# A change to a kernel

A Trainium2 kernel in raw Bass. Each change is traced through the code before it is run; then its result is given, and at the end why.

## The inputs

From the reference program:

~~~python
D_MODEL = 1024
BATCH = 1
SEQ = 256
DEPTH = 2
D_FF = 2816
NORM_EPS = 1e-6
LRU_WIDTH = 512
LRU_HEADS = 8
LRU_HEAD_DIM = LRU_WIDTH // LRU_HEADS
LRU_CONV_WIDTH = 4
LRU_C = 8.0
MLA_HEADS = 8
QK_NOPE_DIM = 64
QK_ROPE_DIM = 32
V_HEAD_DIM = 64
Q_LORA_RANK = 384
KV_LORA_RANK = 256
ROPE_THETA = 10000.0
Q_BLOCK = 128
CONV_CH = 512
CONV_WIDTH = 31
N_BRANCH = 3
IN_A = 2 * LRU_WIDTH
IN_B = Q_LORA_RANK + KV_LORA_RANK + QK_ROPE_DIM
IN_C = 2 * CONV_CH
IN_G = N_BRANCH * D_MODEL
D_IN = IN_A + IN_B + IN_C + IN_G
MAX_POS_OFFSET = 4096
N_HEADS = 16
HEAD_DIM = 64
ATTN_WIDTH = N_HEADS * HEAD_DIM
DILATED_PATTERNS = ((128, 1), (512, 4), (2048, 16))
N_GROUPS = len(DILATED_PATTERNS)
FOX_Q_BLOCK = 128
ROT_DIM = HEAD_DIM // 4
ROPE_THETA_2 = 500000.0
D_FF_2 = -(-8 * D_MODEL // (3 * 256)) * 256
RMS_EPS = 1e-6
NEG_INF = -1e30
N_MIXERS = 2
N_A_LAYERS = (DEPTH + 1) // 2
N_B_LAYERS = DEPTH // 2
_drawn_inputs = setup_inputs
def setup_inputs(seed=0):
    out = dict(first_inputs(seed))
    for name, value in second_inputs(seed + 1).items():
        if name != "x":
            out[name + "_2"] = value
    return out
def setup_inputs(seed=0):
    import zlib
    import numpy as np
    out = dict(_drawn_inputs(seed))
    spreads = {}
    factors = {'ffn1_norm': 3.658,
     'mix_norm': 2.968,
     'lru_b_gate': 8.0,
     'q_norm': 8.0,
     'kv_norm': 8.0,
     'conv_ln_g': 3.847,
     'conv_ln_b': 3.898,
     'ffn2_norm': 4.258,
     'a_norm_2': 6.989,
     'b_norm_2': 6.551,
     'ffn_norm_2': 2.667,
     'final_norm_2': 2.667}
    for name, (base, spread) in spreads.items():
        noise = np.random.default_rng([zlib.crc32(name.encode()), seed]).standard_normal(out[name].shape)
        drawn = base * np.exp(spread * noise) if base else spread * noise
        out[name] = __import__('jax').numpy.asarray(drawn.astype(out[name].dtype))
    for name, factor in factors.items():
        out[name] = (out[name] * factor).astype(out[name].dtype)
    return out
~~~

## The kernel

This version passes the check below. Parts that the changes do not touch are left out, as marked.

~~~python
from contextlib import ExitStack
import numpy as np
import concourse.bass as bass
from concourse import mybir
F32, F32R, BF16, I32 = mybir.dt.float32, mybir.dt.float32r, mybir.dt.bfloat16, mybir.dt.int32
ACT, ALU = mybir.ActivationFunctionType, mybir.AluOpType
AX = mybir.AxisListType.X
P = 128
S, D, DEPTH = 256, 1024, 2
RB = S // P
KT = D // P
FF = 2816
UNITS = FF // 256
W = 512
SLOT = 2048
LRU, CONV, TAPS, LTAPS = 512, 512, 31, 4
QR, KVR, NOPE, ROPE, VD, MH = 384, 256, 64, 32, 64, 8
QK = NOPE + ROPE
HD, NH, GROUPS, ROT = 64, 16, 3, 16
CONV_DVE = 3
EPS = 1e-6
# ... lines 22 to 94 left out
KEYS = ("slot", "turn", "thi", "tdve", "tact", "x", "norm", "gain", "ffn", "unit", "udve", "uact", "mix", "head")
# ... lines 96 to 99 left out
        self.ffn_scale, self.layer = ffn_scale, layer
        self.first, self.final = first, final
        self.next, self.early = None, False
        self.by_residue = self.loads_final_gain = False
        self.slot, self.unit, self.udve, self.uact = at["slot"], at["unit"], at["udve"], at["uact"]
        self.turn, self.thi, self.tdve, self.tact = at["turn"], at["thi"], at["tdve"], at["tact"]
        self.x, self.norm, self.gain, self.ffn, self.mix, self.head = (at[k] for k in ("x", "norm", "gain", "ffn", "mix", "head"))
        self.ring, self.third = at["slot"] % 3, at["slot"] // 3
def bases():
    assert all(COUNTS[p].get("turn", 0) % 2 == 0 for p in COUNTS)
    at, phases = dict.fromkeys(KEYS, 0), []
# ... lines 111 to 115 left out
    for (before, b), (p, after) in zip(phases, phases[1:]):
        after.by_residue = p == "dil"
# ... lines 118 to 127 left out
CON = {}
for _n, _c in (("ident", P), ("invf", ROPE // 2), ("upper", P), ("mask_s", 2 * P), ("mask_d", RB * W), ("dcos", RB * ROT // 2), ("dsin", RB * ROT // 2)):
    CON[_n] = (sum(c for _, c in CON.values()), _c)
FIRST = CON["upper"][0]
NCON = sum(c for _, c in CON.values())
CHUNKS = [("pb0", W), ("pb1", QR + KVR + ROPE - W), ("g00", W), ("g01", W), ("g10", W), ("g11", W), ("g20", W), ("g21", W),
          ("y20", W), ("y21", W)]
def program(nc, w_stream, gains, vecs, gate_w, chunks, b_f, fins, consts, x_in, positions, out):
    ctx = ExitStack()
    with ctx:
        def sb(name, shape, dt=F32):
            return ctx.enter_context(nc.sbuf_tensor(name, shape, dt))
        def sem(name):
            return ctx.enter_context(nc.semaphore(name))
        raw = sb("raw", [P, 3, SLOT])
        whi = sb("whi", [P, 3, SLOT], F32R)
        wlo = sb("wlo", [P, 3, SLOT], F32R)
# ... lines 145 to 149 left out
        con = sb("con", [P, NCON])
        identb = sb("identb", [P, P], BF16)
        maskb = sb("maskb", [P, 2 * P + RB * W], BF16)
        ones = sb("ones", [P, P])
        mean_w = sb("mean_w", [P, P])
        vec = sb("vec", [P, NVEC])
        gain, gain_f = sb("gain", [P, KT]), sb("gain_f", [P, KT])
        small = sb("small", [P, 256])
        arena = sb("arena", [P, 22600])
# ... lines 159 to 163 left out
        ident = con_("ident")
# ... lines 165 to 168 left out
        ss, rs, rs8, ss4, rs4 = sm(2), sm(2), sm(2), sm(4), sm(4)
        mhalf, lsc, lexp, lt = sm(8), sm(4), sm(4), sm(20)
        negmax, den, rden = sm(32), sm(32), sm(32)
        posf, bf_bc = sm(2), sm(NH)
        rs_res, rs_f, ss8, ss_f = sm(2), sm(2), sm(8), sm(4)
        posi = sb("posi", [P, RB], I32)
        mcos, msin = sb("mcos", [P, RB, ROPE // 2]), sb("msin", [P, RB, ROPE // 2])
        ang = sb("ang", [P, 4, RB * ROPE // 2])
# ... lines 177 to 203 left out
        junk = arena[:, o_junk:o_junk + D]
        f_sg, f_h = region(o_mla, RB, 256), region(o_mla + 512, RB, 256)
        gfin = arena[:, o_g:o_g + D]
# ... lines 207 to 213 left out
        d_x = region(16384, RB, D)
# ... lines 215 to 219 left out
        x_o = region(15616, RB, D)
        x_lf = region(17664, 6, RB * NH)
        rscr = [region(o_junk + 256 * n, RB, MH, 16) for n in range(4)]
        loaded = [sem(f"loaded{r}") for r in range(3)]
        hi_done, lo_done, slot_used = sem("hi_done"), sem("lo_done"), sem("slot_used")
        turned, thi, tdve, tact = sem("turned"), sem("turn_hi"), sem("turn_dve"), sem("turn_act")
        x_done, ss_done, r_done = sem("x_done"), sem("ss_done"), sem("r_done")
        silu_done, h_row, ffn_out = sem("silu_done"), sem("h_row_done"), sem("ffn_out_in_psum")
        udve, uact = sem("unit_out_dve"), sem("unit_out_act")
# ... lines 229 to 235 stand in the diff
        pv_done, o_done, item_out = sem("pv_done"), sem("o_row_done"), sem("dil_item_out")
        rs_turned, rs_moved = sem("rs_by_residue_in_psum"), sem("rs_by_residue")
        gain_made, xg_done = sem("combined_gain"), sem("x_times_final_gain")
        lat_row, lat_ss, lat_r = sem("latent_row"), sem("latent_ss"), sem("latent_r")
        lam_dve, lam_act = sem("lambda_dve"), sem("lambda_act")
        pads, xpad_in, xa_done, gates_in, gates_out = sem("pads"), sem("xpad_in"), sem("xa_done"), sem("gates_in_psum"), sem("gates_out")
        tanh_done, sqrt_done, ya_f, ya_hi, ya_lo = (sem(n) for n in ("tanh_done", "sqrt_done", "ya_row", "ya_hi", "ya_lo"))
        sig_out, conv_done, mean_in, cent_done, sq_done, var_in, vare_done, rstd_done, cnorm_done, csilu_done, yc_hi, yc_lo = (
            sem(n) for n in ("glu_sig", "conv_done", "mean_in_psum", "centred", "sq_done", "var_in_psum", "var_eps",
                             "rstd_done", "conv_normed", "conv_silu", "yc_hi", "yc_lo"))
        rope_q, rope_k, conv_pool = sem("rope_q"), sem("rope_k"), sem("conv_pool")
        ix_done, scan_done = sem("i_times_x"), sem("scan_done")
        g_row_in, g_sig = sem("gate_row"), sem("gate_sig")
        merged_done = sem("merged_done")
        rot_done, fox_act, fox_dve, fox_pe, fox_ones = sem("rot_done"), sem("fox_act"), sem("fox_dve"), sem("fox_c_in_psum"), sem("fox_ones")
        stored, pool_waits = sem("stored"), sem("pool_waits")
        phases, _ = bases()
# ... lines 253 to 256 left out
        def run_phases(eng, phase):
            for p, b in phases:
                phase(p, b)
        def ring(b, i):
            return (b.ring + i) % 3
        def third(b, i):
            return b.third + (b.ring + i) // 3
        def product_in(eng, b, units, name):
            eng.wait_ge(slot_used, b.slot + units.slots_upto(name))
        def unit_products(eng, b, j):
            eng.wait_ge(slot_used, b.slot + (2 if isinstance(j, int) and j == 0 else j * 3 + 1))
        def gate_up(b, j):
            if isinstance(j, int) and j == 0:
# ... lines 270 to 276 stand in the diff
            if groups == 1:
                return psum[:, bank0 + h % 2, rb * P:rb * P + n]
            if rb == 0:
                return psum[:, {4: 4, 6: 5}[bank0], 0:n]
            first_bank = {4: 2, 6: 6}[bank0]
# ... lines 282 to 303 left out
        def dil_tiles(u, group):
            pair_, t, g = dil_chunks(u)[group[0]]
            first = "qk".index(t) * GROUPS + g
            return d_T[pair_ % 3][:, first:first + len(group)], [dil_chunks(u)[n][1] for n in group]
        def dil_out(tile):
            return (braT[:, 0, tile], braT[:, 1, tile]) if tile < 4 else (latT[:, 0, tile - 4], latT[:, 1, tile - 4])
        def over(ap, n):
# ... lines 311 to 321 stand in the diff
            sp.dma_start(gain_f[:], gains[sum("gain" in COUNTS[p] for p, _ in phases)]).then_inc(rest_in, 16)
            def load(b, i, more=0):
                sp.wait_ge(lo_done, b.slot + more + (i + 1))
                src = w_stream[bass.ds(b.slot + more + (i + 3), 1)].rearrange("a p n -> (a p) n")
                sp.dma_start(raw[:, ring(b, i)], src).then_inc(loaded[ring(b, i)], 16)
            def next_gain(b):
                sp.wait_ge(tdve, b.tdve + 4)
                src = gains[bass.ds(b.gain + 1, 1)].rearrange("a p n -> (a p) n")
                sp.dma_start(gain[:], src).then_inc(gain_in, 16)
            def ffn(b):
                for i in range(8):
                    load(b, i)
                if not b.final:
                    next_gain(b)
                if b.first:
                    sp.wait_ge(x_done, b.x + 4)
                    sp.dma_start(vec[:], vecs[bass.ds(b.layer, 1)].rearrange("a p n -> (a p) n")).then_inc(vec_in, 16)
                    sp.dma_start(arena[:, o_mla + 5120:o_mla + 6144],
                                 gate_w[bass.ds(b.layer, 1)].rearrange("a p n -> (a p) n")).then_inc(gw_in, 16)
                if b.loads_final_gain:
                    sp.wait_ge(x_done, b.x + 4)
                    sp.dma_start(gfin, fins[1 if b.final else 0].partition_broadcast(P)).then_inc(fin_in, 16)
                with sp.Fori(0, UNITS - 4 if b.final else UNITS - 3) as j:
                    for i in range(8, 11):
                        load(b, i, more=j * 3)
                load(b, 3 * UNITS - 4 if b.final else 3 * UNITS - 1)
            def mix(b):
                chunk_at = (0, 1, 2, 12, 14, 20, 22, 24, 26, 29)
                for i in range(COUNTS["mix"]["slot"]):
                    for c in range(len(CHUNKS)):
                        if chunk_at[c] == i:
                            if c >= 3:
                                sp.wait_ge(bias_used, b.mix * len(CHUNKS) + (c - 2))
                            cols = CHUNKS[c][1]
                            src = chunks[bass.ds(b.mix * len(CHUNKS) + c, 1), 0:cols].rearrange("a n -> (a n)")
                            sp.dma_start(bias[:, c % 3, 0:cols], src.partition_broadcast(P)).then_inc(bias_in[c % 3], 16)
# ... lines 358 to 360 left out
            def heads_mixer(p):
                def run(b):
                    for i in range(COUNTS[p]["slot"]):
                        if i == 8:
                            next_gain(b)
# ... lines 366 to 382 stand in the diff
                    if b.by_residue:
                        act.wait_ge(gain_made, 1)
                for n in (2 * half, 2 * half + 1):
                    act.wait_ge(turned, b.turn + n + 1)
                    for i in range(2):
                        ins = act.activation(in_order(b, xTh[:, 2 * n + i]), by_token(b, tbank(n)[:, i * S:(i + 1) * S]), ACT.Copy,
                                             scale=gain[:, 2 * n + i:2 * n + i + 1])
                    ins.then_inc(thi, 1)
            def squares(b):
                act.wait_ge(x_done, b.x + 4)
                for rb in range(RB):
                    act.activation(junk, x[:, rb], ACT.Square, accum_out=ss[:, rb:rb + 1]).then_inc(ss_done, 1)
# ... lines 395 to 412 left out
            def attention(b, heads, h0, groups, p_rows, p_cols, tail=lambda h: None):
                lag = buffers(groups)
                def turned_out(h):
# ... lines 416 to 418 left out
                    if groups == 1:
                        act.activation(p_cols[h % 2], psum[:, 6 + h % 2, 0:3 * P], ACT.Copy).then_inc(pt_act, 1)
                    else:
                        act.activation(p_cols[h % 2][:, 0:groups * P], turned_p(groups, h, 0), ACT.Copy).then_inc(pt_act, 1)
                for h in range(h0, h0 + heads):
                    for rb in range(RB):
# ... lines 425 to 427 left out
                        signal(act.activation(p_rows[h % 2][rb], scores(groups, h, rb), ACT.Exp, bias=negmax[:, 2 * h + rb:2 * h + rb + 1],
                                              accum_out=den[:, rb * NH + h:rb * NH + h + 1]), exp_done, groups, rb)
                        if rb == (0 if groups > 1 else 1) and h >= h0 + lag:
                            turned_out(h - lag)
                for h in range(h0 + heads - lag, h0 + heads):
                    turned_out(h)
                    tail(h)
            def unit_wait(b, plan, name):
# ... lines 436 to 442 stand in the diff
                split(b, 1)
                def silu(j):
                    unit_products(act, b, j)
                    for rb in range(RB):
                        act.activation(f_sg[:, rb], gate_up(b, j)[:, rb, 0:256], ACT.Silu, scale=rs[:, rb:rb + 1]).then_inc(silu_done, 1)
                def h_hi(j):
                    for rb in range(RB):
                        act.wait_ge(turned, b.turn + j * 2 + (5 + rb))
                        act.activation(h_of(b, j, 0)[:, :, rb * P:(rb + 1) * P], psum[:, 6 + rb, 0:256].rearrange("p (t s) -> p t s", s=P),
                                       ACT.Copy).then_inc(thi, 1)
                def unit(j, ahead=3):
                    split(b, -1, more=j * 3, thirds=j)
                    h_hi(j - 1)
                    split(b, 0, more=j * 3, thirds=j)
                    silu(j)
                    if ahead == 3:
# ... lines 459 to 464 stand in the diff
                if not b.final:
                    split(b, 3 * UNITS - 2)
                h_hi(UNITS - 1)
                if b.next and b.next.by_residue:
                    act.wait_ge(x_done, b.next.x + 2)
                    half_squares(0, 0)
                next_norm(b)
                if not b.final:
                    split(b, 3 * UNITS - 1)
# ... lines 474 to 476 left out
            def mix(b):
# ... lines 478 to 610 left out
            def dil(b):
# ... lines 612 to 640 left out
                def exp(i):
# ... lines 642 to 644 left out
                    act.activation(d_p[i % 2], psum[:, 4 + i % 2], ACT.Exp, bias=negmax[:, i:i + 1],
                                   accum_out=den[:, i:i + 1]).then_inc(exp_done, 1)
# ... lines 647 to 692 left out
            def fox(b):
# ... lines 694 to 709 left out
                def heads_out(t, dst, half):
                    for n in range(4 * half, 4 * half + 4, 2):
                        act.wait_ge(turned, b.turn + plan.place(f"{t}{n}") + 1)
                        act.activation(dst[0:HD + 2, 2 * n:2 * n + 2], tbank(plan.place(f"{t}{n}"))[0:HD + 2].rearrange("p (t s) -> p t s", s=S),
                                       ACT.Copy).then_inc(tact, 1)
                for t, row, dst, scale in (("q", x_q, x_qT, rs8), ("k", x_k, x_kT, rs)):
                    for n in range(2):
# ... lines 717 to 722 left out
                        if t == "q" and n == 0:
# ... lines 724 to 726 left out
                            act.activation(x_k[:, :, :, HD], c, ACT.Copy, scale=-1.0).then_inc(fox_act, 1)
# ... lines 728 to 730 left out
                upto(12)
                first_o = lambda n: hi_turns(b, plan, f"o{n}", xTh[:, 2 * n:2 * n + 2], at_=4 + n)
                attention(b, NH, 0, 1, x_p, x_pt, tail=lambda h: first_o(h - (NH - 2)))
                upto(13)
                for n in range(2, 4):
                    hi_turns(b, plan, f"o{n}", xTh[:, 2 * n:2 * n + 2])
# ... lines 737 to 749 stand in the diff
            def split(b, i, more=0):
# ... lines 751 to 756 stand in the diff
                    for i in range(2):
                        t = 2 * n + i
                        ins = STT(in_order(b, xTl[:, t]), by_token(b, tbank(n)[:, i * S:(i + 1) * S]), gain[:, t:t + 1],
                                  in_order(b, xTh[:, t].bitcast(F32)), ALU.mult, ALU.subtract)
                    ins.then_inc(tdve, 1)
            def lo_turns(b, plan, name, lo, hi, gains_=None, at_=None):
# ... lines 763 to 765 left out
                if gains_ is None:
                    TT(lo, src[:, 0:tiles * S].rearrange("p (t s) -> p t s", s=S), hi.bitcast(F32), ALU.subtract).then_inc(tdve, 1)
# ... lines 768 to 792 left out
            def residual(u0, scale, ready, quarters):
                for c, rb in quarters:
                    ready(c, rb)
                    xs = x[:, rb, c * W:(c + 1) * W]
                    STT(xs, pair(u0 + c)[:, rb], scale, xs, ALU.mult, ALU.add).then_inc(x_done, 1)
            def times_final_gain(c):
                dve.drain()
                for rb in range(RB):
                    cols = slice(c * W, (c + 1) * W)
# ... lines 802 to 805 left out
            def attention(b, heads, h0, groups, p_cols, o_rows, more=lambda h: None):
# ... lines 807 to 814 left out
                def o_out(h):
# ... lines 816 to 820 left out
                    for rb in range(RB):
                        scale = rden[:, rb * NH + h - 7:rb * NH + h + 1].unsqueeze(2).to_broadcast([P, 8, 64])
# ... lines 823 to 825 left out
                for h in range(h0, h0 + heads):
# ... lines 827 to 832 left out
                    more(h)
                    if h - output_lag(groups) >= h0 and (h - output_lag(groups) - h0) % 8 == 7:
                        o_out(h - output_lag(groups))
                for h in range(h0 + heads - lag, h0 + heads):
                    turned_out(h)
                more(h0 + heads)
                o_out(h0 + heads - 1)
            def unit_wait(b, plan, name):
# ... lines 841 to 847 stand in the diff
                def h_rows(j):
                    for rb in range(RB):
                        dve.wait_ge(silu_done, b.ffn * (2 * UNITS) + j * 2 + (rb + 1))
                        ins = STT(f_h[:, rb], gate_up(b, j)[:, rb, 256:512], rs[:, rb:rb + 1], f_sg[:, rb], ALU.mult, ALU.mult)
                    ins.then_inc(h_row, 1)
                def h_lo(j):
                    for rb in range(RB):
                        dve.wait_ge(thi, b.thi + j * 2 + (5 + rb))
                        rows = slice(rb * P, (rb + 1) * P)
                        TT(h_of(b, j, 1)[:, :, rows], psum[:, 6 + rb, 0:256].rearrange("p (t s) -> p t s", s=P),
                           h_of(b, j, 0)[:, :, rows].bitcast(F32), ALU.subtract).then_inc(tdve, 1)
                def unit(j, ahead=3):
                    split(b, -1, more=j * 3)
                    h_lo(j - 1)
                    split(b, 0, more=j * 3)
                    h_rows(j)
                    if ahead == 3:
                        split(b, 1, more=j * 3)
                h_rows(0)
                with dve.Fori(1, UNITS - 1) as j:
                    unit(j)
                unit(UNITS - 1, ahead=2)
                h_lo(UNITS - 1)
                if not b.final:
                    split(b, 3 * UNITS - 2)
                def ready(c, rb):
# ... lines 874 to 880 stand in the diff
                    times_final_gain(0)
                next_norm(b)
                residual(0, b.ffn_scale, ready, ((1, 0), (1, 1)))
                if b.next and b.next.by_residue:
                    times_final_gain(1)
                if not b.final:
                    split(b, 3 * UNITS - 1)
            def mix(b):
                plan, units, M = Order(MIX_TURNS), Order(MIX_UNITS), b.mix
# ... lines 890 to 927 left out
                def merge(n):
# ... lines 929 to 933 left out
                    cols, g, y = slice(c * W, (c + 1) * W), g_row[:, c], pair(units.place(name))
# ... lines 935 to 1071 left out
            def out_proj(b, units, upto):
                last = units.slots_upto("wo1") - 1
                ready = lambda c, rb: product_in(dve, b, units, f"wo{c}")
# ... lines 1075 to 1079 left out
            def dil(b):
# ... lines 1081 to 1171 left out
                def ready(c, rb):
                    dve.wait_ge(slot_used, b.slot + k + 3 + c)
                def normed_residual(c):
                    for rb in range(RB):
                        ready(c, rb)
                        cols = slice(c * W, (c + 1) * W)
# ... lines 1178 to 1183 left out
            def fox(b):
# ... lines 1185 to 1218 left out
                def more(h):
# ... lines 1220 to 1227 left out
                last = units.slots_upto("wo1") - 1
                def ready(c, rb):
                    dve.wait_ge(slot_used, b.slot + last + c)
                upto(last - 1)
                residual(units.place("wo0"), 1.0, ready, ((0, 0), (0, 1)))
                next_norm(b)
# ... lines 1234 to 1251 stand in the diff
            TS, TT = pool.tensor_scalar, pool.tensor_tensor
            def wait(what, count):
                pool.wait_ge(what, count)
                pool.sem_inc(pool_waits, 1)
            def rms(b):
                wait(ss_done, b.norm * 2 + 2)
                TS(rs, ss, 1.0 / D, EPS, ALU.mult, ALU.add)
                pool.drain()
                TT(rs, rs, mhalf[:, 0:2], ALU.pow)
                pool.drain()
                TS(rs8, rs, HD ** -0.5, None, ALU.mult).then_inc(r_done, 1)
            def double_rms(b):
                wait(ss_done, b.norm * 2 + 2)
# ... lines 1265 to 1278 left out
                TT(rs, rs, rs_f, ALU.mult).then_inc(r_done, 1)
            def rotate(x1, x2, cos, sin, t):
                TT(t[0], x1, cos, ALU.mult)
                TT(t[1], x2, sin, ALU.mult)
                TT(t[2], x2, cos, ALU.mult)
                TT(t[3], x1, sin, ALU.mult)
                pool.drain()
                TT(x1, t[0], t[1], ALU.subtract)
# ... lines 1287 to 1292 stand in the diff
                rms(b)
                wait(lat_row, M + 1)
                t = [ang[:, n].rearrange("p (r n) -> p r n", r=RB) for n in range(4)]
                kpe = pb[:, :, QR + KVR:]
                rotate(kpe[:, :, 0:16], kpe[:, :, 16:32], mcos[:], msin[:], t)
                wait(lat_ss, M + 1)
                TS(rs4[:, 0:2], ss4[:, 0:2], 1.0 / QR, EPS, ALU.mult, ALU.add)
                TS(rs4[:, 2:4], ss4[:, 2:4], 1.0 / KVR, EPS, ALU.mult, ALU.add)
# ... lines 1301 to 1303 left out
                TS(rs4[:, 0:2], rs4[:, 0:2], QK ** -0.5, None, ALU.mult).then_inc(lat_r, 1)
                wait(gates_out, M * 2 + 2)
                TT(gi, gi, xa, ALU.mult).then_inc(ix_done, 1)
                wait(turned, b.turn + (plan.place("val1") + 1))
# ... lines 1308 to 1310 left out
                wait(uact, b.uact + units.upto("uq1", "act"))
# ... lines 1312 to 1330 left out
            def dil(b):
# ... lines 1332 to 1343 left out
            def fox(b):
# ... lines 1345 to 1369 left out
            for op, sign in ((ALU.is_gt, 1.0), (ALU.is_lt, -1.0)):
# ... lines 1371 to 1373 left out
                TT(ang[:, 0], ang[:, 0], ang[:, 2], ALU.add)
            pool.drain()
            TS(ang[:, 0], ang[:, 0], 3.1415925, -3.1415925, ALU.min, ALU.max)
            pool.drain()
            TS(ang[:, 1], ang[:, 0], 0.0, None, ALU.max)
            TS(ang[:, 2], ang[:, 0], 0.0, None, ALU.min)
            pool.drain()
# ... lines 1381 to 1398 stand in the diff
                        for k, (s, w) in enumerate(((hi, whi), (hi, wlo), (lo, whi))):
                            ins = pe.matmul(dst(rb), s(kt)[:, rows], w[:, r, at_:at_ + cols],
                                            start=start and n == 0 and k == 0, stop=stop and n == len(kts) - 1 and k == 2)
                return ins
            def norm_turn(b, n):
                pe.wait_ge(x_done, b.x + (2 if n < 2 else 4))
                if n >= 2 or b.early:
# ... lines 1406 to 1414 left out
            def x_ready(b):
                def ready(kt):
# ... lines 1417 to 1424 left out
            def ffn(b):
                if not b.early:
                    norm_turns(b)
                def up(i, half, ready=never, more=0, j=1):
                    ins = use(b, i, [(4 * half + k, k * W) for k in range(4)], W, xh, xl, ready, lambda rb: gate_up(b, j)[:, rb],
                              half == 0, half == 1, more=more)
                    ins.then_inc(slot_used, 1)
                def down_block(i, j, c, rb, more=0, start=False, stop=False):
                    pe.wait_ge(tdve, b.tdve + j * 2 + 6)
                    pe.wait_ge(lo_done, b.slot + more + (i + 1))
                    r, rows = ring(b, i), slice(rb * P, (rb + 1) * P)
                    hh, hl = h_of(b, j, 0), h_of(b, j, 1)
                    for t in range(2):
                        for k, (s, w) in enumerate(((hh, whi), (hh, wlo), (hl, whi))):
# ... lines 1439 to 1450 stand in the diff
                        pe.wait_ge(tdve, b.tdve + j * 2 + (3 + rb))
                        for t in range(2):
                            ins = pe.transpose(psum[:, 6 + rb, t * P:(t + 1) * P], f_h[:, rb, t * P:(t + 1) * P], ident)
                        ins.then_inc(turned, 1)
                def unit(j, first=False):
                    if not first:
                        pe.wait_ge(h_row, b.ffn * UNITS + j)
                    up(-1, 0, more=j * 3)
                    if first:
                        pe.wait_ge(h_row, b.ffn * UNITS + j)
                    turn_h(j - 1)
                    up(0, 1, more=j * 3)
                    down(1, j - 1, more=j * 3, first=first)
                def last_units():
                    j = UNITS - 1
                    pe.wait_ge(h_row, b.ffn * UNITS + j)
                    up(3 * j - 1, 0)
# ... lines 1468 to 1473 stand in the diff
                    turn_h(j)
                    down_block(before, j - 1, 1, 0)
                    down_block(last, j, 0, 0, stop=True).then_inc(ffn_out, 1)
                    down_block(last, j, 0, 1, stop=True).then_inc(ffn_out, 1)
                    down_block(before, j - 1, 1, 1).then_inc(slot_used, 1)
                    norm_turns(b.next)
                    down_block(last, j, 1, 0, stop=True).then_inc(ffn_out, 1)
                    down_block(last, j, 1, 1, stop=True).then_inc(slot_used, 1)
# ... lines 1482 to 1495 stand in the diff
                if t >= 2:
                    before = plan.names[t - 2]
                    if plan.kind[before] == "act":
                        pe.wait_ge(tact, b.tact + plan.upto(before, "act"))
                    else:
                        pe.wait_ge(tdve, b.tdve + plan.upto(before, "split", "dve"))
                for col, rows in parts:
                    ins = pe.transpose(dst[0:rows.shape[1], col:col + P], rows, ident)
# ... lines 1504 to 1510 left out
            def unit_free(b, units, name):
                u = units.place(name)
                if u >= 2:
                    before = units.names[u - 2]
                    if units.kind[before] == "act":
                        pe.wait_ge(uact, b.uact + units.upto(before, "act"))
                    elif units.kind[before] == "dve":
                        pe.wait_ge(udve, b.udve + units.upto(before, "dve"))
# ... lines 1519 to 1527 left out
            def attention(b, heads, h0, groups, p_rows, p_cols, q_of, k_of, masks, v_of, before_pv=lambda: None):
                lag = buffers(groups)
                def qk(h, rb):
# ... lines 1531 to 1534 left out
                    for g0 in range(0, groups, per):
                        gs = range(g0, min(g0 + per, groups))
                        cols = slice(g0 * keys, (gs[-1] + 1) * keys)
# ... lines 1538 to 1593 left out
            def mix(b):
# ... lines 1595 to 1598 left out
                ready = x_ready(b)
# ... lines 1600 to 1699 left out
            def out_proj(b, plan, units, t, i, between):
                def ready(kt):
# ... lines 1702 to 1705 left out
            def dil(b):
# ... lines 1707 to 1840 left out
            def fox(b):
# ... lines 1842 to 1879 left out
                def out(c, k):
                    u = units.place(f"wo{c}")
                    def ready(kt):
# ... lines 1883 to 1903 left out
def weight_slots(a):
# ... lines 1905 to 1908 left out
    def ffn(w1, w2):
        def up(j):
            gu = np.concatenate([w1[:, 256 * j:256 * (j + 1)], w1[:, FF + 256 * j:FF + 256 * (j + 1)]], axis=1)
            yield from unit(gu, 0, W)
        def down(j):
            yield tiles_of(w2, (2 * j, 2 * j + 1), 0, D)
        yield from up(0)
        for j in range(1, UNITS):
            yield from up(j)
            yield from down(j - 1)
        yield from down(UNITS - 1)
    def mix(n):
# ... lines 1921 to 1933 left out
        yield from unit(ukv, 0, D, per=2)
# ... lines 1935 to 1962 left out
def shape_constants():
    i = np.arange(P)
    con = np.zeros((P, NCON), np.float32)
# ... lines 1966 to 1985 left out
def kernel(**inputs):
# ... lines 1987 to 1997 left out
    gains = np.stack([columns(v) for v in norms])
# ... lines 1999 to 2042 left out
~~~

## The check

Each version is built for the chip and then run in the instruction-level simulator with its race detector on. The run must end, and the outputs must be finite and agree with the reference within bounds. A version can fail by a data race, a semaphore race, a deadlock, NaN or inf, wrong values, a read of memory that it has not written, or a refusal by the build. The simulator fills memory that was never written with NaN and refuses most reads of bytes that still belong to an earlier tile.

## Change 1, to the kernel above

~~~diff
--- before.py
+++ after.py
@@ -229,7 +229,10 @@
         gain_in, vec_in, gw_in, fin_in = sem("gain_in"), sem("vec_in"), sem("gate_w_in"), sem("final_gain_in")
         bias_in = [sem(f"bias_in{r}") for r in range(3)]
         bias_used = sem("bias_used")
-        pos_in, con_in, x_loaded, rest_in = sem("positions_in"), sem("first_constants_in"), sem("x_in"), sem("other_constants_in")
+        pos_in, con_in, rest_in = sem("positions_in"), sem("first_constants_in"), sem("other_constants_in")
+        x_loaded = [sem(f"x_in{c}") for c in range(2)]
+        piece_in, piece_hi, piece_lo = [sem(f"first_piece_in{n}") for n in range(4)], sem("first_piece_hi"), sem("first_piece_lo")
+        out_act, out_dve = sem("out_quarter_act"), sem("out_quarter_dve")
         masks_done, trig_act, trig_pool = sem("masks_done"), sem("trig_act"), sem("trig_pool")
         s_in, max_done, exp_done, p_turned = sem("scores_in_psum"), sem("max_done"), sem("exp_done"), sem("p_turned")
         pt_act, pt_dve = sem("pt_out_act"), sem("pt_out_dve")
@@ -270,7 +273,7 @@
                 return pair(1 if b.final else 0)
             return psum[:, 4:6]
         def h_of(b, j, part):
-            t0 = 2 if b.next and isinstance(j, int) and j == UNITS - 1 else 0
+            t0 = 2 if isinstance(j, int) and j == UNITS - 1 else 0
             return braT[:, part, t0:t0 + 2]
         def place(groups, bank0, h, rb):
             n = groups * (rb + 1) * P
@@ -311,11 +314,17 @@
             return ap.unsqueeze(1).to_broadcast([ap.shape[0], n, ap.shape[1]])
         @block.sync
         def _(sp):
-            sp.dma_start(posi[:], positions).then_inc(pos_in, 16)
+            def x_half(c):
+                sp.dma_start(x[:, :, c * W:(c + 1) * W], x_in.rearrange("(r p) c -> p r c", p=P)[:, :, c * W:(c + 1) * W]).then_inc(x_loaded[c], 16)
+            def first_piece(n):
+                sp.dma_start(raw[:, 0, n * W:(n + 1) * W], w_stream[0, :, n * W:(n + 1) * W]).then_inc(piece_in[n], 16)
             sp.dma_start(con[:, 0:FIRST], consts[:, 0:FIRST]).then_inc(con_in, 16)
-            sp.dma_start(x[:], x_in.rearrange("(r p) c -> p r c", p=P)).then_inc(x_loaded, 16)
-            sp.dma_start(gain[:], gains[0]).then_inc(gain_in, 16)
-            for s in range(3):
+            x_half(0)
+            first_piece(0)
+            x_half(1)
+            for n in range(1, 4):
+                first_piece(n)
+            for s in range(1, 3):
                 sp.dma_start(raw[:, s], w_stream[s]).then_inc(loaded[s], 16)
             sp.dma_start(con[:, FIRST:], consts[:, FIRST:]).then_inc(rest_in, 16)
             sp.dma_start(bf_bc, b_f.partition_broadcast(P)).then_inc(rest_in, 16)
@@ -366,17 +375,25 @@
                         load(b, i)
                 return run
             run_phases(sp, lambda p, b: {"ffn": ffn, "mix": mix, "dil": heads_mixer("dil"), "fox": heads_mixer("fox"), "fin": lambda b: None}[p](b))
-            sp.wait_ge(x_done, phases[-1][1].x + 8)
-            sp.dma_start(out.rearrange("(r p) c -> p r c", p=P), x[:]).then_inc(stored, 16)
-            sp.wait_ge(stored, 16)
+            for rb in range(RB):
+                sp.wait_ge(out_dve, rb + 1)
+                sp.dma_start(out[rb * P:(rb + 1) * P, W:], x[:, rb, W:]).then_inc(stored, 16)
+            sp.wait_ge(stored, 16 * 2 * RB)
         @block.scalar
         def _(act):
             def split(b, i, more=0, thirds=0):
                 r = ring(b, i + 2)
-                act.wait_ge(loaded[r], (third(b, i + 2) + thirds) * 16 + 16)
+                act.wait_ge(loaded[r], (third(b, i + 2) + thirds - (ring(b, i + 2) == 0)) * 16 + 16)
                 if not (i == 0 and isinstance(more, int)):
                     act.wait_ge(slot_used, b.slot + more + i)
                 act.activation(whi[:, r], raw[:, r], ACT.Copy).then_inc(hi_done, 1)
+            def first_hi(n):
+                act.wait_ge(piece_in[n], 16)
+                ins = act.activation(whi[:, 0, n * W:(n + 1) * W], raw[:, 0, n * W:(n + 1) * W], ACT.Copy)
+                if n == 3:
+                    ins.then_inc(hi_done, 1)
+                else:
+                    ins.then_inc(piece_hi, 1)
             def norm_hi(b, half):
                 if half == 0:
                     act.wait_ge(gain_in, b.gain * 16 + 16)
@@ -436,7 +453,12 @@
                 product_in(act, b, plan, name)
             def ffn(b):
                 if not b.early:
+                    first_hi(0)
                     norm_hi(b, 0)
+                    for n in range(1, 4):
+                        first_hi(n)
+                    act.wait_ge(loaded[1], 16)
+                    act.activation(whi[:, 1], raw[:, 1], ACT.Copy).then_inc(hi_done, 1)
                 norm_hi(b, 1)
                 squares(b)
                 split(b, 0)
@@ -459,6 +481,10 @@
                         split(b, 1, more=j * 3, thirds=j)
                 act.wait_ge(r_done, b.norm + 1)
                 silu(0)
+                if not b.early:
+                    act.wait_ge(trig_pool, 1)
+                    act.activation(msin[:], ang[:, 0].rearrange("p (r n) -> p r n", r=RB), ACT.Sin)
+                    act.activation(mcos[:], ang[:, 1].rearrange("p (r n) -> p r n", r=RB), ACT.Sin).then_inc(trig_act, 1)
                 with act.Fori(1, UNITS - 1) as j:
                     unit(j)
                 unit(UNITS - 1, ahead=2)
@@ -737,13 +763,29 @@
                 upto(COUNTS["fox"]["slot"] - 2)
                 next_norm(b)
                 upto(COUNTS["fox"]["slot"] - 1)
-            act.wait_ge(trig_pool, 1)
-            act.activation(msin[:], ang[:, 0].rearrange("p (r n) -> p r n", r=RB), ACT.Sin)
-            act.activation(mcos[:], ang[:, 1].rearrange("p (r n) -> p r n", r=RB), ACT.Sin).then_inc(trig_act, 1)
-            for s in range(2):
-                act.wait_ge(loaded[s], 16)
-                act.activation(whi[:, s], raw[:, s], ACT.Copy).then_inc(hi_done, 1)
-            run_phases(act, lambda p, b: {"ffn": ffn, "mix": mix, "dil": dil, "fox": fox, "fin": squares}[p](b))
+            def fin(b):
+                def square(rb, c):
+                    act.wait_ge(x_done, b.x + 2 * rb + c + 1)
+                    n = 2 * rb + c
+                    ins = act.activation(junk[:, 0:W], x[:, rb, c * W:(c + 1) * W], ACT.Square, accum_out=ss8[:, n:n + 1])
+                    if c:
+                        ins.then_inc(ss_done, 1)
+                    act.drain()
+                def out_left(rb):
+                    act.wait_ge(r_done, b.norm + rb + 1)
+                    act.wait_ge(xg_done, 4 + 2 * rb + 2)
+                    act.activation(x[:, rb, 0:W], d_x[:, rb, 0:W], ACT.Copy, scale=rs[:, rb:rb + 1]).then_inc(out_act, 1)
+                    act.wait_ge(out_act, rb + 1)
+                    act.dma_start(out[rb * P:(rb + 1) * P, 0:W], x[:, rb, 0:W]).then_inc(stored, 16)
+                square(0, 0)
+                square(0, 1)
+                square(1, 0)
+                out_left(0)
+                square(1, 1)
+                out_left(1)
+            act.dma_start(posi[:], positions).then_inc(pos_in, 16)
+            act.dma_start(gain[:], gains[0]).then_inc(gain_in, 16)
+            run_phases(act, lambda p, b: {"ffn": ffn, "mix": mix, "dil": dil, "fox": fox, "fin": fin}[p](b))
         @block.vector
         def _(dve):
             TS, TT, STT = dve.tensor_scalar, dve.tensor_tensor, dve.scalar_tensor_tensor
@@ -751,6 +793,14 @@
                 r = ring(b, i + 2)
                 dve.wait_ge(hi_done, b.slot + more + (i + 3))
                 TT(wlo[:, r], raw[:, r], whi[:, r].bitcast(F32), ALU.subtract).then_inc(lo_done, 1)
+            def first_lo(n):
+                if n == 3:
+                    dve.wait_ge(hi_done, 1)
+                else:
+                    dve.wait_ge(piece_hi, n + 1)
+                cols = slice(n * W, (n + 1) * W)
+                ins = TT(wlo[:, 0, cols], raw[:, 0, cols], whi[:, 0, cols].bitcast(F32), ALU.subtract)
+                ins.then_inc(lo_done if n == 3 else piece_lo, 1)
             def norm_lo(b, half):
                 for n in (2 * half, 2 * half + 1):
                     dve.wait_ge(thi, b.thi + (n + 1))
@@ -841,7 +891,14 @@
                 product_in(dve, b, plan, name)
             def ffn(b):
                 if not b.early:
+                    first_lo(0)
                     norm_lo(b, 0)
+                    dve.wait_ge(x_loaded[1], 16)
+                    dve.sem_inc(x_done, 2)
+                    for n in range(1, 4):
+                        first_lo(n)
+                    dve.wait_ge(hi_done, 2)
+                    TT(wlo[:, 1], raw[:, 1], whi[:, 1].bitcast(F32), ALU.subtract).then_inc(lo_done, 1)
                 norm_lo(b, 1)
                 split(b, 0)
                 split(b, 1)
@@ -874,7 +931,20 @@
                     if c == 1 and rb == 1:
                         dve.wait_ge(slot_used, b.slot + 3 * UNITS)
                     else:
-                        dve.wait_ge(ffn_out, b.ffn * 3 + (2 * c + rb + 1))
+                        dve.wait_ge(ffn_out, b.ffn * 3 + (2 * c + rb + 1 if b.next else 2 * rb + c + 1))
+                def last_rows(c, rb):
+                    dve.drain()
+                    cols = slice(c * W, (c + 1) * W)
+                    TT(d_x[:, rb, cols], x[:, rb, cols], gfin[:, cols], ALU.mult).then_inc(xg_done, 1)
+                if not b.next:
+                    dve.wait_ge(fin_in, 32)
+                    residual(0, b.ffn_scale, ready, ((0, 0), (1, 0)))
+                    last_rows(0, 0)
+                    last_rows(1, 0)
+                    for c in range(2):
+                        residual(0, b.ffn_scale, ready, ((c, 1),))
+                        last_rows(c, 1)
+                    return
                 residual(0, b.ffn_scale, ready, ((0, 0), (0, 1)))
                 if b.next and b.next.by_residue:
                     dve.wait_ge(fin_in, 16)
@@ -1234,18 +1304,14 @@
                 residual(units.place("wo0"), 1.0, ready, ((1, 0), (1, 1)))
                 upto(last)
             def fin(b):
-                dve.wait_ge(r_done, b.norm + 1)
-                dve.wait_ge(fin_in, 32)
-                for c in range(2):
-                    for rb in range(RB):
-                        xs = x[:, rb, c * W:(c + 1) * W]
-                        STT(xs, xs, rs[:, rb:rb + 1], gfin[:, c * W:(c + 1) * W], ALU.mult, ALU.mult).then_inc(x_done, 1)
-            dve.wait_ge(x_loaded, 16)
+                for rb in range(RB):
+                    dve.wait_ge(r_done, b.norm + rb + 1)
+                    dve.drain()
+                    TS(x[:, rb, W:], d_x[:, rb, W:], rs[:, rb:rb + 1], None, ALU.mult).then_inc(out_dve, 1)
             dve.memset(ones[:], 1.0)
-            dve.memset(mean_w[:], 1.0 / CONV).then_inc(x_done, 4)
-            for s in range(2):
-                dve.wait_ge(hi_done, s + 1)
-                TT(wlo[:, s], raw[:, s], whi[:, s].bitcast(F32), ALU.subtract).then_inc(lo_done, 1)
+            dve.memset(mean_w[:], 1.0 / CONV)
+            dve.wait_ge(x_loaded[0], 16)
+            dve.sem_inc(x_done, 2)
             run_phases(dve, lambda p, b: {"ffn": ffn, "mix": mix, "dil": dil, "fox": fox, "fin": fin}[p](b))
         @block.gpsimd
         def _(pool):
@@ -1287,6 +1353,7 @@
                 return TT(x2, t[2], t[3], ALU.add)
             def mix(b):
                 plan, units, M = Order(MIX_TURNS), Order(MIX_UNITS), b.mix
+                wait(trig_act, 1)
                 wait(x_done, b.x + 4)
                 pool.memset(xpad[:, :, 0:LTAPS - 1], 0.0)
                 pool.memset(cpad[:, :, 0:TAPS - 1], 0.0).then_inc(pads, 1)
@@ -1381,18 +1448,37 @@
             TT(ang[:, 1], ang[:, 1], ang[:, 2], ALU.subtract)
             pool.drain()
             TS(ang[:, 1], ang[:, 1], -1.0, np.pi / 2, ALU.mult, ALU.add).then_inc(trig_pool, 1)
-            wait(trig_act, 1)
-            wait(rest_in, 48)
-            pool.tensor_copy(identb[:], ident)
-            m0 = CON["mask_s"][0]
-            pool.tensor_copy(maskb[:], con[:, m0:m0 + 2 * P + RB * W]).then_inc(masks_done, 1)
-            run_phases(pool, lambda p, b: {"ffn": rms, "mix": mix, "dil": dil, "fox": fox, "fin": rms}[p](b))
+            def masks():
+                wait(rest_in, 48)
+                pool.tensor_copy(identb[:], ident)
+                m0 = CON["mask_s"][0]
+                pool.tensor_copy(maskb[:], con[:, m0:m0 + 2 * P + RB * W]).then_inc(masks_done, 1)
+            def ffn(b):
+                rms(b)
+                if not b.early:
+                    masks()
+            def fin(b):
+                for rb in range(RB):
+                    wait(ss_done, b.norm * 2 + rb + 1)
+                    r = rs[:, rb:rb + 1]
+                    TT(r, ss8[:, 2 * rb:2 * rb + 1], ss8[:, 2 * rb + 1:2 * rb + 2], ALU.add)
+                    pool.drain()
+                    TS(r, r, 1.0 / D, EPS, ALU.mult, ALU.add)
+                    pool.drain()
+                    TT(r, r, mhalf[:, 0:1], ALU.pow).then_inc(r_done, 1)
+            run_phases(pool, lambda p, b: {"ffn": ffn, "mix": mix, "dil": dil, "fox": fox, "fin": fin}[p](b))
         @block.tensor
         def _(pe):
             def use(b, i, kts, cols, hi, lo, ready, dst, start, stop, more=0, order=None, done=None):
                 r = ring(b, i)
-                pe.wait_ge(lo_done, b.slot + more + (i + 1))
+                first = isinstance(i, int) and isinstance(more, int) and b.slot + more + i == 0
+                if not first:
+                    pe.wait_ge(lo_done, b.slot + more + (i + 1))
                 for n, (kt, at_) in enumerate(kts):
+                    if first and n < 3:
+                        pe.wait_ge(piece_lo, n + 1)
+                    elif first:
+                        pe.wait_ge(lo_done, 1)
                     ready(kt)
                     for rb in range(RB):
                         rows = slice(rb * P, (rb + 1) * P)
@@ -1439,12 +1525,10 @@
                             ins = pe.matmul(pair(c)[:, rb], s[:, t, rows], w[:, r, t * D + c * W:t * D + (c + 1) * W],
                                             start=start and t == 0 and k == 0, stop=stop and t == 1 and k == 2)
                     return ins
-                def down(i, j, more=0, first=False, last=False):
+                def down(i, j, more=0, first=False):
                     for c in range(2):
                         for rb in range(RB):
-                            ins = down_block(i, j, c, rb, more, first, last)
-                            if last and not (c == 1 and rb == 1):
-                                ins.then_inc(ffn_out, 1)
+                            ins = down_block(i, j, c, rb, more, first)
                     ins.then_inc(slot_used, 1)
                 def turn_h(j):
                     for rb in range(RB):
@@ -1468,6 +1552,18 @@
                     turn_h(j - 1)
                     up(3 * j, 1)
                     before, last = 3 * j + 1, 3 * j + 2
+                    if not b.next:
+                        down_block(before, j - 1, 0, 0)
+                        down_block(before, j - 1, 1, 0)
+                        pe.wait_ge(h_row, b.ffn * UNITS + UNITS)
+                        turn_h(j)
+                        down_block(before, j - 1, 0, 1)
+                        down_block(last, j, 0, 0, stop=True).then_inc(ffn_out, 1)
+                        down_block(last, j, 1, 0, stop=True).then_inc(ffn_out, 1)
+                        down_block(before, j - 1, 1, 1).then_inc(slot_used, 1)
+                        down_block(last, j, 0, 1, stop=True).then_inc(ffn_out, 1)
+                        down_block(last, j, 1, 1, stop=True).then_inc(slot_used, 1)
+                        return
                     down_block(before, j - 1, 0, 0)
                     down_block(before, j - 1, 0, 1)
                     pe.wait_ge(h_row, b.ffn * UNITS + UNITS)
@@ -1482,14 +1578,9 @@
                 up(0, 0, ready=x_ready(b), j=0)
                 up(1, 1, ready=x_ready(b), j=0)
                 unit(1, first=True)
-                with pe.Fori(2, UNITS - 1 if b.next else UNITS) as j:
+                with pe.Fori(2, UNITS - 1) as j:
                     unit(j)
-                if b.next:
-                    last_units()
-                else:
-                    pe.wait_ge(h_row, b.ffn * UNITS + UNITS)
-                    turn_h(UNITS - 1)
-                    down(3 * UNITS - 1, UNITS - 1, last=True)
+                last_units()
             def turn(b, plan, name, parts, at_=None):
                 t = plan.place(name)
                 dst = tbank(t) if at_ is None else bank(at_)
~~~

### Trace

1. Hunks in order.
 - Semaphores: `x_loaded` becomes two; `piece_in[4]`, `piece_hi`, `piece_lo`, `out_act` and `out_dve` are new.
 - `h_of`: the last unit uses `braT` tiles 2:4 in every ffn.
 - SP start: x comes in two halves and slot 0 in four pieces; `posi` and `gain` move to the ACT queue.
 - SP tail: right halves of `out`, then `stored` at 64.
 - ACT: `loaded[0]` counts one lower, `first_hi`, trig moved after `silu(0)`, new `fin`.
 - DVE: `first_lo`, `sem_inc(x_done, 2)` twice, last ffn by rows into `d_x`, new `fin`.
 - Pool: the `trig_act` wait moves into `mix`, masks after the first `rms`, new `fin`.
 - PE: per-piece waits in `use`; the final ffn goes through `last_units`.

2. `loaded[0]`. Slot 0 no longer increments it. Slot 3 has ring 0 and third 1, so `(1 - 1) * 16 + 16` = 16, the first increment. Slot 6 needs 32, the second. Rings 1 and 2 keep slots 1 and 2 at 16. In `Fori`, `thirds=j` adds one per trip while the ring stays fixed. The smallest slot a `split` handles is 2, so slot 0 never asks for 0. Counts agree.

3. First slot. `first_hi(0..2)` give `piece_hi` 1..3 and `first_hi(3)` gives `hi_done` 1; slot 1 gives 2. DVE: `piece_lo` 1..3, `lo_done` 1, then 2. The next `split(b, 0)` waits for `hi_done` 3. In PE `use`, `b.slot + more + i == 0` holds only for `up(0, 0)` of the first ffn; its columns are `k * W`, exactly piece k. Could SP's `load(b, 0)` overwrite `raw[:, 0]` while pieces 0 to 2 are being read? It waits for `lo_done` 1, issued after the other three subtractions on DVE, which the Trainium skill calls strict FIFO; the ACT reads precede those through `piece_hi` and `hi_done`. No overlap.

4. Does the start deadlock? DVE waits for `x_loaded[0]`, raises `x_done` to 2, and runs `first_lo(0)`, which needs ACT `first_hi(0)` and so only a DMA. `norm_lo(b, 0)` needs `thi` 1 and 2, hence PE turns 0 and 1, which ask only for `x_done` 2. Those turns read columns 0..511, the half loaded. Then comes `x_loaded[1]` and `x_done` 4, which turns 2, 3 and `squares` want. ACT between its two `norm_hi` halves waits only for DMAs. The chain moves.

5. `dve.sem_inc(x_done, 2)` runs on the sequencer and so does not show the memsets complete. Does any reader rely on that? For x it only has to follow `wait_ge(x_loaded[c], 16)`, a preceding wait in the same stream. `ones` and `mean_w` lost the increment that covered them; their reading lines are left out. By the name `mean_in`, `mean_w` belongs to mix, and `ones` likely belongs to fox; both are reached after many DVE increments issued behind the memsets in FIFO order. Nothing printed reads them earlier.

6. `gain` and `posi`. ACT queues both DMAs first; `norm_hi` waits for `gain_in` 16. The second gain waits for `tdve` 4, which follows all of `norm_hi` and `norm_lo`, so it can neither meet the first wait nor overwrite live data.

7. Trig and masks. Pool sends `trig_pool` before its phases, and ACT takes it after `r_done` and `silu(0)`. Pool no longer stops for `trig_act` before `rms`, so there is no cycle. `mix` waits for `trig_act` before reusing `ang` or reading `mcos`. `masks()` follows `rms` with `rest_in` 48 from three DMAs still on SP. Waits on `masks_done` are left out.

8. Final ffn on PE, j = 10. The loop runs 2..9; `last_units` uses slots 29, 30, `before` 31, `last` 32. ACT unit 10 splits 29 and 30, which are slots 31 and 32; SP's last load, 29, brings slot 32. `slot_used` reaches 30, 31, 32, 33. `turn_h(10)` needs `tdve` 23 and 24: 4 from the norm plus 20. `down_block(last, ...)` needs 26, given by `h_lo(10)`. `down_block(before, 9)` still reads `braT` 0:2 while `h_hi(10)` writes 2:4, so the widened `h_of` is what keeps the new interleaving apart.

9. Quarter order. PE `ffn_out`: (c0,rb0) 1, (c1,rb0) 2, (c0,rb1) 3, then `slot_used` for (c1,rb1). DVE waits `2 * rb + c + 1`: 1, 2, 3, then `slot_used` 33. Does PE write a bank while DVE reads it? Each (c, rb) is its own bank of a pair, and its `last` block is its final write, so no.

10. `fin` counts. Residual order gives `x_done` = `b.x + 2 * rb + c + 1`, matching `square`. `ss_done` rises once per row; Pool adds the two halves of `ss8`, with drains, and sends `r_done` `b.norm + 1`, then `+ 2`. Pool's write of `rs` follows the DVE residuals and so the last `h_rows`. `xg_done` 6 and 8 suppose four earlier increments from `times_final_gain`; that body is left out, but two calls over `RB` rows fit.

11. x reused as output. ACT writes `x[:, 0, 0:W]` after `xg_done` 6 (DVE's reads done) and its own drained squares. DVE writes `x[:, 0, W:]` after `r_done`, which follows ACT's square of that quarter through `ss_done`. `last_rows` drains between residual and product, and `fin` drains before reading `d_x`. `out_left(0)` waits on Pool and DVE, neither of which waits for `square(1, 1)` to serve row 0.

12. `d_x` is arena 16384..18431. The passing code's ffn before dil computes `x` times `gfin` while f_h is live, apparently into `d_x`; offsets `o_g` and `o_junk` are left out. The fox views there are dead by then. `fin_in` 32 precedes the products. The four stores total 64 on `stored`, the only value awaited, and ACT's store waits for `out_act`, so its copy has completed.

13. Weighing. No printed line gives a fault. The riskiest new access is the final unit's `h_of` write beside PE's reads of unit 9, closed by `t0 = 2 if isinstance(j, int) and j == UNITS - 1`; next is ACT's write over x, closed by `act.wait_ge(xg_done, 4 + 2 * rb + 2)`. What remains is the unseen `xg_done` base and arena offsets. A pass is the forecast.

Verdict before the run: it passes the check (chance of passing: 80 in 100).

### Result

The version passed the check. It also gave the right result on a Trainium2 chip.

## Why change 1 passed

A near version failed with a data race:

~~~text
RaceCondition: Single-core race (core 0)
READ(arena) without proper synchronization with prior op WRITE(arena) which is DVE instruction #1356, but this READ is only synchronized with DVE instructions through #1355.
Prior Instruction I-4804 : DVE TensorTensor out=[dt.float32@arena_set+17920:[[22600, 128], [1, 512]]] in=[dt.float32@x_set+1536:[[2048, 128], [1, 512]], dt.float32@arena_set+2560:[[22600, 128], [1, 512]]] op=AluOpType.mult  update:S[x_times_final_gain]++1
[cut]
~~~

From that version to this one:

~~~diff
--- before.py
+++ after.py
@@ -1307,4 +1307,5 @@
                 for rb in range(RB):
                     dve.wait_ge(r_done, b.norm + rb + 1)
+                    dve.drain()
                     TS(x[:, rb, W:], d_x[:, rb, W:], rs[:, rb:rb + 1], None, ALU.mult).then_inc(out_dve, 1)
             dve.memset(ones[:], 1.0)
~~~

The easiest place to break is the new DVE `fin`, which reads `d_x` behind its own engine's writes. `last_rows(1, 1)` issues the last product and signals only `xg_done`. `fin` waits on `r_done`. That chain runs from the residual's `x_done` to ACT's `square(1, 1)`, Pool and `r_done`, so it proves the residual finished but not the product after it.

ACT's wait on `xg_done` 8 does not help: it comes after `r_done` in `out_left(1)`, and DVE never waits on it.

`dve.drain()` in `fin` closes the gap. The Trainium skill's PSUM page says drain waits for the engine to go fully idle; its VectorE page says program order alone does not make a same-engine read after write safe.

The near version lacks only that line. Its write is at arena 17920 = 16384 + 1024 + 512, which is `d_x[:, 1, W:]`, and it updates `x_times_final_gain`. The message has the read synchronized only through DVE #1355, not #1356. The reading instruction is not printed, but the only line that differs guards the `TS` in `fin`, row 1 of that `TS` reads `d_x[:, 1, W:]`, and ACT's `fin` reads only `d_x[:, rb, 0:W]`. Row 0's products are covered by the later drains in `last_rows`.

The near version on a chip: not run.

The trace in hindsight. The forecast was right. Step 11 decided it: "`fin` drains before reading `d_x`". It did not show why `r_done` alone falls short, and step 13 named `h_of` and ACT's write over x as riskiest instead of this read. One aside in step 12 is false: in the ffn before dil `f_h` is no longer live at the product, since `times_final_gain(0)` follows the `ffn_out` waits and PE raises `ffn_out` only after `turn_h(j)` of the last unit has read `f_h`. The final ffn keeps that order, so the aside cost nothing; The near message settles part of step 12: the final product does write `d_x` at base 16384, and its gain operand at arena 2560 puts `gfin` at 2048. Steps 5, 7, 10 and 12 leaned on left-out lines (readers of `ones` and `mean_w`, waits on `masks_done`, the body of `times_final_gain`, `o_junk`). The pass is consistent with them, and the `xg_done` base of 4 fits a run that ended with right values.

To carry over. When a fused last step is split into a product and a later scaling on the same engine, check whether the semaphore waited on proves the product finished or only an instruction before it; if only the latter, an explicit drain or a wait that covers the product, such as one on the product's own semaphore, must stand ahead of the read.
